# A change to a kernel

A Trainium2 kernel in raw Bass. Each change is traced through the code before it is run; then its result is given, and at the end why.

## The inputs

From the reference program:

~~~python
D_MODEL = 1024
BATCH = 1
SEQ = 512
DEPTH = 1
HEAD_DIM = 64
ROPE_THETA = 10000.0
EPS = 1e-6
GRID_W = 64
DIL_PAIRS = ((128, 1), (512, 4), (2048, 16))
N_GROUPS_A = len(DIL_PAIRS)
HEADS_PER_GROUP_A = 4
A_QBLOCK = 64
N_Q_HEADS_B = 8
N_KV_HEADS_B = 2
B_QBLOCK = 128
N_BRANCHES = 2
A_QKV_WIDTH = N_GROUPS_A * 3 * HEADS_PER_GROUP_A * HEAD_DIM
A_OUT_WIDTH = HEADS_PER_GROUP_A * HEAD_DIM
B_Q_WIDTH = N_Q_HEADS_B * HEAD_DIM
B_KV_WIDTH = 2 * N_KV_HEADS_B * HEAD_DIM
IN_WIDTH = A_QKV_WIDTH + B_Q_WIDTH + B_KV_WIDTH + N_BRANCHES * D_MODEL
N_EXPERTS = 64
N_EXPERT_GROUPS = 8
TOPK_GROUPS = 4
TOP_K = 8
EXPERT_FF = D_MODEL // 4
ROUTED_SCALE = 2.5
MOE_BLOCK = 128
kernel_name = 'hybrid_dilated_gqa2d_gated_moe_encoder'
_drawn_inputs = setup_inputs
def setup_inputs(seed: int = 0) -> dict:
    key = jax.random.key(seed)
    ks = jax.random.split(key, 20)
    def nrm(k, shape, scale):
        return jax.random.normal(k, shape, jnp.float32) * scale
    return {
        'x': nrm(ks[0], (BATCH, SEQ, D_MODEL), 1.0),
        'norm1_g': 1.0 + nrm(ks[1], (DEPTH, D_MODEL), 0.02),
        'w_in': nrm(ks[2], (DEPTH, D_MODEL, IN_WIDTH), D_MODEL ** -0.5),
        'q_norm_a': 1.0 + nrm(ks[3], (DEPTH, HEAD_DIM), 0.02),
        'k_norm_a': 1.0 + nrm(ks[4], (DEPTH, HEAD_DIM), 0.02),
        'q_norm_b': 1.0 + nrm(ks[5], (DEPTH, HEAD_DIM), 0.02),
        'k_norm_b': 1.0 + nrm(ks[6], (DEPTH, HEAD_DIM), 0.02),
        'w_branch_a': nrm(ks[7], (DEPTH, A_OUT_WIDTH, D_MODEL), A_OUT_WIDTH ** -0.5),
        'w_branch_b': nrm(ks[8], (DEPTH, B_Q_WIDTH, D_MODEL), B_Q_WIDTH ** -0.5),
        'w_out': nrm(ks[9], (DEPTH, D_MODEL, D_MODEL), D_MODEL ** -0.5),
        'norm2_g': 1.0 + nrm(ks[10], (DEPTH, D_MODEL), 0.02),
        'w_router': nrm(ks[11], (DEPTH, D_MODEL, N_EXPERTS), D_MODEL ** -0.5),
        'router_bias': nrm(ks[12], (DEPTH, N_EXPERTS), 0.01),
        'we_gate': nrm(ks[13], (DEPTH, N_EXPERTS, D_MODEL, EXPERT_FF), D_MODEL ** -0.5),
        'we_up': nrm(ks[14], (DEPTH, N_EXPERTS, D_MODEL, EXPERT_FF), D_MODEL ** -0.5),
        'we_down': nrm(ks[15], (DEPTH, N_EXPERTS, EXPERT_FF, D_MODEL), EXPERT_FF ** -0.5),
        'ws_gate': nrm(ks[16], (DEPTH, D_MODEL, EXPERT_FF), D_MODEL ** -0.5),
        'ws_up': nrm(ks[17], (DEPTH, D_MODEL, EXPERT_FF), D_MODEL ** -0.5),
        'ws_down': nrm(ks[18], (DEPTH, EXPERT_FF, D_MODEL), EXPERT_FF ** -0.5),
    }
def setup_inputs(seed=0):
    import zlib
    import numpy as np
    out = dict(_drawn_inputs(seed))
    spreads = {}
    factors = {'norm1_g': 2.899, 'k_norm_a': 3.505, 'q_norm_b': 8.0, 'k_norm_b': 3.285}
    for name, (base, spread) in spreads.items():
        noise = np.random.default_rng([zlib.crc32(name.encode()), seed]).standard_normal(out[name].shape)
        drawn = base * np.exp(spread * noise) if base else spread * noise
        out[name] = __import__('jax').numpy.asarray(drawn.astype(out[name].dtype))
    for name, factor in factors.items():
        out[name] = (out[name] * factor).astype(out[name].dtype)
    return out
~~~

## The kernel

This version passes the check below. Parts that the changes do not touch are left out, as marked.

~~~python
from contextlib import ExitStack
import numpy as np
import concourse.bass as bass
from concourse import mybir
F32 = mybir.dt.float32
BF16 = mybir.dt.bfloat16
I32 = mybir.dt.int32
ALU = mybir.AluOpType
ACT = mybir.ActivationFunctionType
AXIS = mybir.AxisListType
P = 128
S, D = 512, 1024
T = S // P
K = D // P
HD = 64
HALF = 512
# ... lines 17 to 23 left out
E, FF = 64, D // 4
# ... lines 25 to 28 left out
CAP = 96
BLOCKS = -(-S // CAP)
NOV = (S * TOPK) // (CAP + 1)
NSLOT = 3
SLOT = 3 * K * FF
QKV_CHUNKS = 6
L_GATE = QKV_CHUNKS
L_OUT = L_GATE + 4
L_SHARED = L_OUT + 2
# ... lines 38 to 56 left out
def host_constants():
# ... lines 58 to 73 left out
    ident = np.eye(P)
# ... lines 75 to 90 left out
def wait_for(eng, sem, n):
    if not isinstance(n, int) or n > 0:
        eng.wait_ge(sem, n)
class Steps:
    def __init__(self, eng, sem):
        self.eng, self.sem, self.n, self.at = eng, sem, 0, 0
    def done(self, ins):
        ins.then_inc(self.sem, 1)
        self.n += 1
        return self.n
    def wait(self):
        self.eng.wait_ge(self.sem, self.at + self.n)
def build(nc, a, out, xn2_rows, y_rows):
    ctx = ExitStack()
    with ctx:
        def sb(name, words, dt=F32):
            return ctx.enter_context(nc.sbuf_tensor(name, [P, words], dt))
        def sem(name):
            return ctx.enter_context(nc.semaphore(name))
        ring = sb("ring", NSLOT * SLOT)
        xs_t = sb("xs", T * D)
        xT_t = sb("xT", K * S)
        pairs_t = sb("pairs", NPAIR * S)
        v_t = sb("v", 3 * T * 256 + T * 128)
# ... lines 115 to 122 left out
        gain_t = sb("gains", 4 * HD + E)
        ps_t = ctx.enter_context(nc.psum_tensor("banks", [P, 8 * HALF], F32))
        def view(t, off, *shape):
            n = int(np.prod(shape))
            v = t[:, off:off + n]
            if len(shape) == 1:
                return v
            names = "abcd"[:len(shape)]
            return v.rearrange(f"p ({' '.join(names)}) -> p {' '.join(names)}",
                               **{c: s for c, s in zip(names[1:], shape[1:])})
        def bank(b, n=HALF, off=0):
            return ps_t[:, b * HALF + off:b * HALF + off + n]
        xs = view(xs_t, 0, T, D)
        xT = view(xT_t, 0, K, S)
        pairs = view(pairs_t, 0, NPAIR, S)
        merged = view(pairs_t, 0, T, D)
        x2T = view(pairs_t, T * D, K, S)
# ... lines 140 to 148 left out
        xnorm = [view(prob_t, i * D, D) for i in range(2)]
        yT = view(work_t, 0, 6, S)
        squares = [view(work_t, i * HALF, 8, HD) for i in range(2)]
        normed = [view(work_t, (2 + i) * HALF, 8, HD) for i in range(2)]
        turned = [view(work_t, (4 + i) * HALF, 8, HD) for i in range(2)]
        rotated = [view(work_t, (6 + i) * HALF, 8, HD) for i in range(2)]
        ident = misc_t[:, 0:P]
# ... lines 156 to 158 left out
        below_b, ones_b = bf_t[:, 0:P], bf_t[:, P:2 * P]
        g1c, g2c = view(small_t, 0, K), view(small_t, K, K)
# ... lines 161 to 167 left out
        gains = view(gain_t, 0, 4, HD)
        bias_b = view(gain_t, 4 * HD, E)
        row_t = sb("gain_row", 4 * HD + E)
        eps_c = small_t[:, 100:101]
        first_root = small_t[:, 101:102]
        gated = [view(v_t, i * HALF, HALF) for i in range(2)]
        gatedB = [view(v_t, (2 + i) * HALF, HALF) for i in range(2)]
        xg = [view(v_t, i * D, D) for i in range(3)]
        xgT = [view(xT_t, i * D, K, P)[:, :, 0:CAP] for i in range(3)]
        h_s = view(xT_t, 3 * D, FF)
        act_s = view(xT_t, 3 * D + FF, FF)
        hT_s = view(xT_t, 3 * D + 2 * FF, 2, P)
        y_s = [view(pairs_t, i * D, D) for i in range(3)]
        junk1 = view(work_t, 0, D)
# ... lines 182 to 187 stand in the diff
        repl = view(prob_t, 768, T, E)
        mask = view(prob_t, 1024, T, E)
        wts = view(prob_t, 1280, T, E)
        pos = view(prob_t, 1536, T, E)
# ... lines 192 to 204 left out
        cnt = view(work_t, 264, E)
        maskb = view(work_t, 512, T * E // 2).bitcast(BF16).rearrange("p (t e) -> p t e", t=T)
# ... lines 207 to 215 left out
        more_f = view(work_t, 1100, E)
# ... lines 217 to 221 left out
        ov_list = view(work_t, 1372, NOV + 1).bitcast(I32)
        ov_pos = view(work_t, 1424, T)
        ov_placed3 = view(work_t, 1432, 3)
        ov_num = view(work_t, 1443, 1)
        x_loaded = [sem(f"x_loaded{t}") for t in range(T)]
        first_loaded = sem("first_consts_loaded")
        second_loaded = sem("second_consts_loaded")
        row_loaded = sem("gain_row_loaded")
        rope_loaded = sem("rope_loaded")
        gains_ready = sem("gains_ready")
        tok_copied = sem("token_index_copied")
        dst_copied = sem("row_index_copied")
        ring_loaded = [sem(f"ring_loaded{i}") for i in range(NSLOT)]
        ones_ready = sem("ones_ready")
        gains_ps = sem("gains_broadcast_ps")
# ... lines 237 to 267 left out
        merged_turned = sem("merged_turned")
        mT_ready = sem("mT_ready")
        out_done = sem("out_done")
        h_ready = sem("h_ready")
        std2_ready = sem("std2_ready")
        xn2_ready = sem("xn2_ready")
# ... lines 274 to 279 stand in the diff
        pos_done = sem("pos_done")
        moving_ready = sem("moving_ready")
        onehot_ready = sem("onehot_ready")
        placed_done = sem("placed_done")
# ... lines 284 to 291 left out
        shared_added = sem("shared_added")
# ... lines 293 to 298 left out
        more_counted = sem("further_blocks_counted")
# ... lines 300 to 308 left out
        rows_loaded = [sem(f"rows_loaded{i}") for i in range(NSLOT)]
# ... lines 310 to 320 left out
        wr = wr_s[:, :].rearrange("p (k e) -> p k e", k=K)
        xn2_t = xn2_rows.rearrange("(p t) d -> p t d", t=T)
        y_tok = y_rows.rearrange("(p t c) d -> p t c d", t=T, c=TOPK)
        def slot(load):
            return ring[:, (load % NSLOT) * SLOT:(load % NSLOT + 1) * SLOT]
        def chunk_w(load):
            return slot(load)[:, 0:K * HALF].rearrange("p (k n) -> p k n", k=K)
        DMAS = {n: 2 if L_GATE <= n < L_OUT else 3 if n == L_SHARED else 1 for n in range(L_EXPERT)}
        landed, per_slot = {}, [0] * NSLOT
        for n in range(L_EXPERT):
            per_slot[n % NSLOT] += 16 * DMAS[n]
            landed[n] = per_slot[n % NSLOT]
        def wait_load(eng, n):
            eng.wait_ge(ring_loaded[n % NSLOT], landed[n])
        def expert_slot(ex):
            return (L_EXPERT + ex.c) % NSLOT
# ... lines 337 to 339 left out
        EXPERTS_IN_0 = sum((L_EXPERT + e) % NSLOT == 0 for e in range(E))
        def ffn_parts(s):
            w = ring[:, s * SLOT:(s + 1) * SLOT]
            return (w[:, 0:2 * K * FF].rearrange("p (s k f) -> p s k f", s=2, k=K),
                    w[:, 2 * K * FF:].rearrange("p (c d) -> p c d", c=2))
        NP = QKV_CHUNKS * T
        UNITS = []
        for r in range(T * HA):
            t, h = divmod(r, HA)
            UNITS += [("A", t, h), ("B", t, 2 * h), ("B", t, 2 * h + 1)]
        NU = len(UNITS)
        NM = 2 * 2 * T
# ... lines 352 to 357 stand in the diff
            sp.wait_ge(out_ready, u + 1)
            sp.dma_start(out_rows[:, t, half * HALF:(half + 1) * HALF],
                         xs[:, t, half * HALF:(half + 1) * HALF]).then_inc(out_stored, 16)
        def further_blocks(eng, body):
            eng.wait_ge(more_counted, 1)
            count = eng.value_load(ov_list[0:1, 0:1], min_val=0, max_val=NOV)
            with eng.If(count > 0):
                eng.wait_ge(more_listed, 1)
                with eng.Fori(0, count) as j:
                    body(j, eng.value_load(ov_list[0:1, bass.ds(j + 1, 1)], min_val=0, max_val=E - 1))
        @block.sync
        def _(sp):
            def load(n, dst, src):
                sp.dma_start(dst, src).then_inc(ring_loaded[n % NSLOT], 16)
            for t in range(T):
                sp.dma_start(xs[:, t, :], x_rows[:, t, :]).then_inc(x_loaded[t], 16)
                if t == 0:
                    sp.dma_start(misc_t[:, :], a["misc"]).then_inc(first_loaded, 16)
                    sp.dma_start(g1c, a["norm1_g"].rearrange("o (p k) -> (o p) k", k=K)).then_inc(first_loaded, 16)
# ... lines 377 to 383 left out
            for n in range(QKV_CHUNKS):
                if n >= NSLOT:
                    sp.wait_ge(proj_done, T * (n - NSLOT + 1))
                load(n, chunk_w(n), w_in[:, :, n * HALF:(n + 1) * HALF])
                if n == 0:
                    sp.dma_start(pairs_t[:, 0:4 * T * HD], a["rope"]).then_inc(rope_loaded, 16)
                if n == NSLOT - 1:
# ... lines 391 to 393 left out
                    ]:
                        sp.dma_start(dst, src).then_inc(second_loaded, 16)
            for i in range(4):
                half, br = i // 2, i % 2
                n = L_GATE + i
                if i < NSLOT:
                    sp.wait_ge(proj_done, T * (n - NSLOT + 1))
# ... lines 401 to 410 left out
            def load_ffn(n, gate, up, down, wait=True):
# ... lines 412 to 417 left out
            def store_xn2(t):
                sp.wait_ge(xn2_ready, t + 1)
                sp.dma_start(xn2_t[:, t, :], xnorm[t % 2]).then_inc(xn2_stored[t % 2], 16)
# ... lines 421 to 457 left out
            for u in range(NC):
                t, half = divmod(u, 2)
                if u < NSLOT:
                    sp.wait_ge(down_done, E + T)
                else:
                    sp.wait_ge(rows_summed, u - NSLOT + 1)
                sp.dma_start(ring[:, (u % NSLOT) * SLOT:(u % NSLOT) * SLOT + TOPK * HALF]
                             .rearrange("p (c d) -> p c d", c=TOPK),
                             y_tok[:, t, :, half * HALF:(half + 1) * HALF]).then_inc(rows_loaded[u % NSLOT], 16)
# ... lines 467 to 472 left out
        def _(act_e):
            act_e.wait_ge(ones_ready, 1)
            nc.scalar.activation(first_root, eps_c, ACT.Sqrt)
            for t in range(T):
                act_e.wait_ge(x_loaded[t], 16)
                nc.scalar.activation(junk1, xs[:, t, :], ACT.Square, accum_out=ssq[:, t:t + 1]).then_inc(act, 1)
                act_e.wait_ge(act, t + 1)
                nc.scalar.activation(std[:, t:t + 1], ssq[:, t:t + 1], ACT.Sqrt, bias=eps_c,
                                     scale=1.0 / D).then_inc(std1_ready, 1)
            def store_pairs(m):
                c, t = divmod(m, T)
                pr = CHUNKS[c]["pairs"]
                act_e.wait_ge(pairs_turned, m + 1)
                if m == 0:
                    act_e.wait_ge(tables_ready, 1)
# ... lines 488 to 490 left out
            for m in range(NP):
                c, t = divmod(m, T)
                act_e.wait_ge(proj_done, m + 1)
                wait_for(act_e, sums_ready, m - 1)
                nc.scalar.activation(squares[m % 2], bank(m % 4).rearrange("p (h d) -> p h d", d=HD),
                                     ACT.Square).then_inc(squares_ready, 1)
                for c0, n, (br, g) in CHUNKS[c]["value"]:
                    dst = vA[:, t, g, :] if br == "A" else vB[:, t, :]
                    nc.scalar.copy(dst, bank(m % 4, n, c0))
                act_e.wait_ge(sums_ready, m + 1)
                wait_for(act_e, normed_ready, m - 1)
                nc.scalar.activation(hstd[m % 2], hss[m % 2], ACT.Sqrt, bias=eps_c,
                                     scale=1.0 / HD).then_inc(hstd_ready, 1)
# ... lines 504 to 506 left out
            for n in range(NU + 1):
                if n < NU:
                    a_unit, i = n % 3 == 0, n % 3
                    act_e.wait_ge(max_ready, n + 1)
                    wait_for(act_e, probs_turned, n - 2)
                    nc.scalar.activation(prob[i], prob[i] if a_unit else bank(1 + i), ACT.Exp, bias=neg_max[i],
                                         accum_out=den[i]).then_inc(probs_ready, 1)
                if n >= 1:
                    m = n - 1
                    act_e.wait_ge(probs_turned, m + 1)
                    wait_for(act_e, pv_done, m - 2)
                    nc.scalar.copy(probT[m % 3][:, 0:4, :],
                                   bank(5 if m % 3 == 2 else 4).rearrange("p (j q) -> p j q", q=P)
                                   ).then_inc(probT_act, 1)
            for m in range(NM):
# ... lines 522 to 544 stand in the diff
                nc.scalar.activation(act_s[0:m], bank(2, FF)[0:m], ACT.Silu).then_inc(silu_ready, 1)
            def scale_rows(ex):
                act_e.wait_ge(down_done, ex.n + (T + 1))
                act_e.wait_ge(w_ready, ex.n + 1)
# ... lines 549 to 555 stand in the diff
                silu(T + c)
                scale_rows(Expert(c - 1))
            with act_e.Fori(0, LOOPS) as i:
                for j in range(3):
                    ex = Expert(LOOP0 + j, i)
                    silu(ex.n + T)
                    scale_rows(ex.next(-1))
            for c in range(LAST0, E):
                silu(T + c)
                scale_rows(Expert(c - 1))
            scale_rows(Expert(E - 1))
            def further(j, e):
                silu(j + (E + T))
                act_e.wait_ge(down_done, j + (E + T + 1))
                nc.scalar.activation(y_s[0][0:CAP], bank2(4)[0:CAP], ACT.Copy,
                                     scale=w_b[0:CAP, 0:1]).then_inc(y_scaled, 1)
            further_blocks(act_e, further)
        @block.vector
        def _(v):
# ... lines 575 to 579 left out
            def norm_rows(t, std_sem, std_c, rstd_c, waits):
# ... lines 581 to 585 left out
                return nc.vector.tensor_scalar(xnorm[t % 2], xs[:, t, :], rstd_c[:, t:t + 1], None, ALU.mult)
            def store_turned(t, src0, gain, dst):
                for h in range(2):
                    ins = nc.vector.tensor_tensor(
                        dst[:, 4 * h:4 * h + 4, t * P:(t + 1) * P],
                        bank(src0 + h).rearrange("p (j q) -> p j q", q=P),
                        spread(gain[:, 4 * h:4 * h + 4], 4, P), ALU.mult)
                return ins
            v.wait_ge(first_loaded, 16 * 2)
# ... lines 595 to 610 stand in the diff
                v.wait_ge(squares_ready, m + 1)
                nc.vector.tensor_reduce(hss[b], squares[b], AXIS.X, ALU.add).then_inc(sums_ready, 1)
                v.wait_ge(hstd_ready, m + 1)
                step.done(nc.vector.reciprocal(hrstd[b], hstd[b]))
                step.wait()
                wait_for(v, cos_done, m - 1)
                nc.vector.tensor_tensor(normed[b], bank(m % 4).rearrange("p (h d) -> p h d", d=HD),
                                        spread(hrstd[b], 8, HD), ALU.mult).then_inc(normed_ready, 1)
# ... lines 619 to 622 left out
                for kind, c0, n, o0, copies in CHUNKS[c]["norm"]:
                    blocks = 1 if kind in (QA, KA) else 2
                    hw = HD // (2 * blocks)
                    src = normed[b][:, c0 // HD:c0 // HD + n, :].rearrange("p h (b s x) -> p h b s x", b=blocks, s=2)
                    tab = sing[kind][:, t, :].rearrange("p (b s x) -> p b s x", b=blocks, s=2)
                    for cp in range(copies):
                        dst = turned[b][:, o0 + cp:o0 + cp + copies * (n - 1) + 1:copies, :].rearrange(
                            "p h (b s x) -> p h b s x", b=blocks, s=2)
                        for s_ in range(2):
                            if blocks == 1:
                                last = nc.vector.tensor_tensor(
                                    dst[:, :, 0, s_, :], src[:, :, 0, 1 - s_, :],
                                    tab[:, 0, s_, :].unsqueeze(1).to_broadcast([P, n, hw]), ALU.mult)
                            else:
                                last = nc.vector.tensor_tensor(
                                    dst[:, :, :, s_, :], src[:, :, :, 1 - s_, :],
                                    tab[:, :, s_, :].unsqueeze(1).to_broadcast([P, n, blocks, hw]), ALU.mult)
# ... lines 640 to 643 left out
                nc.vector.tensor_tensor(rotated[b][:, 0:heads, :], rotated[b][:, 0:heads, :],
                                        turned[b][:, 0:heads, :], ALU.add).then_inc(rotated_ready, 1)
            for n in range(NU + 3):
                if n < NU:
# ... lines 648 to 650 left out
                    if br == "A":
                        wait_for(v, probs_turned, n - 2)
                        if n == 0:
                            v.wait_ge(second_loaded, 16 * 3)
# ... lines 655 to 661 left out
                        nc.vector.tensor_scalar(neg_max[0], pmax[0], pmax[1], -1.0,
                                                ALU.max, ALU.mult).then_inc(max_ready, 1)
                    else:
                        wait_for(v, probs_ready, n - 2)
                        nc.vector.tensor_reduce(neg_max[i], bank(1 + i), AXIS.X, ALU.max,
                                                negate=True).then_inc(max_ready, 1)
                if 1 <= n <= NU:
# ... lines 669 to 673 left out
                    nc.vector.tensor_scalar(prob[i], prob[i], rden[i], None, ALU.mult).then_inc(probs_scaled, 1)
# ... lines 675 to 687 left out
            for m in range(NM):
                hb, t = divmod(m, T)
                half, br = divmod(hb, 2)
                v.wait_ge(gated_ready, m + 1)
                if br == 0:
                    dst = merged[:, t, half * HALF:(half + 1) * HALF]
                else:
                    i = half * T + t
# ... lines 696 to 713 stand in the diff
                v.wait_ge(scores_ready, 1)
                for i in range(2):
                    v.wait_ge(xn2_stored[i], 16 * (T // 2))
                step.done(nc.vector.tensor_tensor(sel, scores, bias_b.unsqueeze(1).to_broadcast([P, T, E]), ALU.add))
                nc.vector.memset(gs16, MASKED)
                nc.vector.memset(low_ones, 1.0)
                step.done(nc.vector.memset(low, 1.0))
                step.wait()
                for t in range(T):
                    for g in range(EG):
                        ins = nc.vector.max(out=m8[:, t, g, :], in_=sel[:, t, 8 * g:8 * g + 8])
                step.done(ins)
                step.wait()
                step.done(nc.vector.tensor_tensor(gs16[:, :, 0:EG], m8[:, :, :, 0], m8[:, :, :, 1], ALU.add))
                step.wait()
            def route_b():
                for t in range(T):
                    ins = nc.vector.max(out=gm8[:, t, :], in_=gs16[:, t, :])
                step.done(ins)
                step.wait()
                step.done(nc.vector.memset(gm8[:, :, TOPG:8], MASKED))
                step.wait()
                for t in range(T):
                    ins = nc.vector.match_replace(out=gr16[:, t, :], in_to_replace=gm8[:, t, :],
                                                  in_values=gs16[:, t, :], imm_value=2 * MASKED)
                step.done(ins)
                step.wait()
                step.done(nc.vector.tensor_tensor(gmask, gr16[:, :, 0:EG], gs16[:, :, 0:EG], ALU.not_equal))
                step.wait()
                nc.vector.tensor_scalar(gpen, gmask, -MASKED, MASKED, ALU.mult, ALU.add)
                step.done(nc.vector.tensor_tensor(group(selm), group(sel),
                                                  gmask.unsqueeze(3).to_broadcast([P, T, EG, 8]), ALU.mult))
                step.wait()
                step.done(nc.vector.tensor_tensor(group(selm), group(selm),
                                                  gpen.unsqueeze(3).to_broadcast([P, T, EG, 8]), ALU.add))
                step.wait()
                for t in range(T):
                    ins = nc.vector.max(out=top8[:, t, :], in_=selm[:, t, :])
                step.done(ins)
                step.wait()
                for t in range(T):
                    ins = nc.vector.match_replace(out=repl[:, t, :], in_to_replace=top8[:, t, :],
                                                  in_values=selm[:, t, :], imm_value=3 * MASKED)
                step.done(ins)
                step.wait()
                step.done(nc.vector.tensor_tensor(mask, repl, selm, ALU.not_equal))
                step.wait()
                nc.vector.tensor_copy(maskb, mask).then_inc(mask_ready, 1)
            def route_c():
                step.done(nc.vector.tensor_tensor(wts, scores, mask, ALU.mult))
                step.wait()
                step.done(nc.vector.tensor_reduce(wsum, wts, AXIS.X, ALU.add))
                step.wait()
                step.done(nc.vector.reciprocal(wrec, wsum))
                step.wait()
                step.done(nc.vector.tensor_scalar(wrec, wrec, ROUTED_SCALE, None, ALU.mult))
                for t in range(T):
                    ins = nc.vector.tensor_tensor_scan(rank[:, t, :], low[:, t, :], mask[:, t, :], 0.0,
                                                       ALU.mult, ALU.add)
                step.done(ins)
                step.wait()
                nc.vector.tensor_tensor(rank, rank, mask, ALU.subtract)
                step.done(nc.vector.tensor_tensor(wts, wts, spread(wrec, T, E), ALU.mult))
                step.wait()
            def route_d():
                for t in range(T):
                    nc.vector.tensor_copy(moving[:, t, :, 0:6],
                                          place_parts[:, t, :].unsqueeze(1).to_broadcast([P, E, 6]))
                step.done(nc.vector.tensor_copy(moving[:, :, :, 6], wts))
                step.wait()
                nc.vector.tensor_tensor(moving[:, :, :, 3], moving[:, :, :, 3], rank, ALU.add)
                step.done(nc.vector.tensor_tensor(low, wts, moving[:, :, :, 6], ALU.subtract))
                step.wait()
                step.done(nc.vector.tensor_copy(moving[:, :, :, 7], low))
                step.wait()
                step.done(nc.vector.tensor_tensor(tmp_w, low, moving[:, :, :, 7], ALU.subtract))
                step.wait()
                step.done(nc.vector.tensor_copy(moving[:, :, :, 8], tmp_w))
                step.wait()
                step.done(nc.vector.tensor_scalar(pos, mask, -4096.0, 4096.0, ALU.mult, ALU.add))
                step.wait()
                v.wait_ge(pos_done, 1)
                nc.vector.tensor_tensor(pos, pos, bank(7, T * E).rearrange("p (t e) -> p t e", e=E),
                                        ALU.add)
                nc.vector.tensor_copy(cnt, bank(7, E, T * E)).then_inc(moving_ready, 1)
            def product(u, m=CAP):
                v.wait_ge(silu_ready, u + 1)
                wait_for(v, hid_turned, u)
                nc.vector.tensor_tensor(h_s[0:m], act_s[0:m], bank(2, FF, FF)[0:m], ALU.mult).then_inc(hid_ready, 1)
            def store_hidT(u, m=CAP):
                v.wait_ge(hid_turned, u + 1)
                wait_for(v, down_done, u)
                nc.vector.tensor_copy(hT_s[:, :, 0:m], bank(3, FF).rearrange("p (c q) -> p c q", q=P)[:, :, 0:m]
                                      ).then_inc(hidT_ready, 1)
# ... lines 808 to 832 stand in the diff
                wait_for(v, placed_done, ex.n - 2)
                nc.vector.tensor_tensor(onehot[ex.buf], slot_row[:, 0:CAP].unsqueeze(1).to_broadcast([P, T, CAP]),
                                        pos[:, :, bass.ds(ex.n, 1)].to_broadcast([P, T, CAP]),
                                        ALU.is_equal).then_inc(onehot_ready, 1)
            def store_places(ex):
                v.wait_ge(placed_done, ex.n + 1)
                nc.vector.tensor_reduce(slots(placed[:, bass.ds(ex.n, 1), :]).rearrange("p o c -> p (o c)"),
                                        slots(bank(6, 9)).rearrange("p (c j) -> p c j", j=3), AXIS.X, ALU.add
                                        ).then_inc(parts_summed, 1)
# ... lines 842 to 854 stand in the diff
                for h in range(2):
                    ins = nc.vector.tensor_tensor(
                        xgT[ex.buf][:, 4 * h:4 * h + 4, :],
                        bank(h).rearrange("p (j q) -> p j q", q=P)[:, :, 0:CAP],
                        spread(g2c[:, 4 * h:4 * h + 4], 4, CAP), ALU.mult)
# ... lines 860 to 867 left out
            product(T)
            def turn(ex):
                if ex.i is not None or ex.c + 1 < E:
                    store_gT(ex.next(1))
                store_hidT(ex.n + (T - 1))
                ahead = ex.i is not None or ex.c + AHEAD < E
                if ahead:
                    one_hot(ex.next(AHEAD))
                slot_weight(ex)
                product(ex.n + T)
                if ahead:
                    store_places(ex.next(AHEAD))
# ... lines 880 to 887 left out
            def list_further():
# ... lines 889 to 911 left out
                nc.vector.tensor_copy(ov_list[:, 1:NOV + 1], ov_e).then_inc(more_listed, 1)
            def further(j, e):
# ... lines 914 to 927 left out
                nc.vector.tensor_scalar(slots(dst_b[:, 0:1]), slots(ov_placed3[:, 1:2]), float(AWAY), None,
                                        ALU.add).then_inc(ov_indexed, 1)
# ... lines 930 to 944 left out
            for u in range(NC):
                t, half = divmod(u, 2)
                v.wait_ge(rows_loaded[u % NSLOT], 16 * (u // NSLOT + 1))
# ... lines 948 to 952 left out
                x_part = xs[:, t, half * HALF:(half + 1) * HALF]
                nc.vector.tensor_tensor(x_part, x_part, red, ALU.add).then_inc(out_ready, 1)
        @block.gpsimd
        def _(g):
            g.wait_ge(rope_loaded, 16)
            g.wait_ge(gains_ready, 1)
            for kind in range(4):
                cos_r, sin_r = rope_raw[2 * (kind // 2)], rope_raw[2 * (kind // 2) + 1]
                blocks = 1 if kind in (QA, KA) else 2
                hw = HD // (2 * blocks)
                nc.gpsimd.tensor_tensor(cosg[kind], cos_r, gains[:, kind, :].unsqueeze(1).to_broadcast([P, T, HD]),
                                        ALU.mult)
                for b in range(blocks):
                    for s_ in range(2):
                        o, i = (2 * b + s_) * hw, (2 * b + 1 - s_) * hw
                        last = nc.gpsimd.tensor_tensor(
                            sing[kind][:, :, o:o + hw], sin_r[:, :, o:o + hw],
                            gains[:, kind, i:i + hw].unsqueeze(1).to_broadcast([P, T, hw]), ALU.mult)
            last.then_inc(tables_ready, 1)
            g.wait_ge(tables_ready, 1)
            for m in range(NP):
                c, t = divmod(m, T)
# ... lines 975 to 977 left out
                for kind, c0, n, o0, copies in CHUNKS[c]["norm"]:
                    for cp in range(copies):
                        last = nc.gpsimd.tensor_tensor(
                            rotated[b][:, o0 + cp:o0 + cp + copies * (n - 1) + 1:copies, :],
                            normed[b][:, c0 // HD:c0 // HD + n, :],
                            cosg[kind][:, t, :].unsqueeze(1).to_broadcast([P, n, HD]), ALU.mult)
                last.then_inc(cos_done, 1)
            for i in range(2 * T):
                half, t = divmod(i, T)
                g.wait_ge(product_ready, (2 * half + 1) * T + t + 1)
                part = merged[:, t, half * HALF:(half + 1) * HALF]
# ... lines 989 to 994 stand in the diff
            step.wait()
            for i in range(2):
                g.wait_ge(xn2_stored[i], 16 * (T // 2))
            last_token, last_row = g.to_reg(S - 1), g.to_reg(S * TOPK - 1)
# ... lines 999 to 1053 left out
        def _(pe):
            mm, turn_to = nc.tensor.matmul, nc.tensor.transpose
            pe.wait_ge(ones_ready, 1)
            def turn_rows(rows, b0, m=P):
                for k in range(K):
                    ins = turn_to(bank(b0 + k // 4, m, (k % 4) * P), rows[0:m, k:D:K], ident[0:m, 0:m])
                return ins
            pe.wait_ge(first_loaded, 16 * 2)
            for t in range(T):
                pe.wait_ge(xn_ready, t + 1)
                wait_for(pe, xT_ready, t - 1)
                turn_rows(xnorm[t % 2], 2 * (t % 2)).then_inc(xn_turned, 1)
                if t == 1:
                    pe.wait_ge(row_loaded, 16 * 5)
                    mm(bank(7, 4 * HD + E), ones_t[0:1, :], row_t[0:1, :], start=True, stop=True).then_inc(gains_ps, 1)
            def turn_pairs(m):
# ... lines 1070 to 1072 left out
                if m == 0:
                    pe.wait_ge(gains_ready, 1)
# ... lines 1075 to 1117 left out
            def weigh(n):
# ... lines 1119 to 1133 left out
                for j, val in enumerate(vals):
                    ins = mm(bank(7 if br == "A" else 6, P)[r:r + HD], val, probT[n % 3][:, j, :],
# ... lines 1136 to 1147 left out
            for m in range(NM):
                hb, t = divmod(m, T)
                half, br = divmod(hb, 2)
# ... lines 1151 to 1155 left out
                for k in range(K):
                    mm(bank(bg), xT[:, k, t * P:(t + 1) * P], chunk_w(n)[:, k, :], start=(k == 0), stop=(k == K - 1))
                if m == 0:
                    pe.wait_ge(yT_a_ready, T * HA // 2)
                    pe.wait_ge(yT_b_ready, T * HB // 2)
                wb = slot(n)[:, K * HALF:]
                js = range(0, 2) if br == 0 else range(2, 6)
                for j in js:
# ... lines 1164 to 1199 stand in the diff
                for k in range(K):
                    ins = mm(bank(2)[0:m].rearrange("p (s f) -> p s f", s=2), lhs(k), w[:, :, k, :],
                             start=(k == 0), stop=(k == K - 1))
                ins.then_inc(gu_done, 1)
            def turn_hidden(u, m=CAP):
                pe.wait_ge(hid_ready, u + 1)
                wait_for(pe, hidT_ready, u)
                for c in range(2):
                    ins = turn_to(bank(3, m, c * P), h_s[0:m, c:FF:2], ident[0:m, 0:m])
                ins.then_inc(hid_turned, 1)
            def down(u, s, m=CAP):
                pe.wait_ge(hidT_ready, u + 1)
                _, w = ffn_parts(s)
                for half in range(2):
                    for c in range(2):
# ... lines 1215 to 1241 stand in the diff
                for t in range(T):
# ... lines 1243 to 1252 stand in the diff
                turn_rows(xg[ex.buf], 0, CAP).then_inc(g_turned, 1)
            def expert_gate_up(ex):
                wait_expert(pe, ex)
                pe.wait_ge(gT_ready, ex.n + 1)
                gate_up(ex.n + T, lambda k: xgT[ex.buf][:, k, :], expert_slot(ex))
            def expert_down(ex):
                if isinstance(ex.n, int) and ex.n == 0:
                    pe.wait_ge(shared_added, T)
                else:
                    pe.wait_ge(y_scaled, ex.n)
                down(ex.n + T, expert_slot(ex))
# ... lines 1264 to 1266 left out
            def turn(ex):
                if ex.i is not None or ex.c + 1 < E:
                    turn_gathered(ex.next(1))
                turn_hidden(ex.n + (T - 1))
                expert_gate_up(ex)
                if ex.i is not None or ex.c + AHEAD < E:
                    place(ex.next(AHEAD))
# ... lines 1274 to 1283 left out
            def further(j, e):
# ... lines 1285 to 1290 left out
                turn_rows(xg[0], 0, CAP).then_inc(g_turned, 1)
# ... lines 1292 to 1316 left out
~~~

## The check

Each version is built for the chip and then run in the instruction-level simulator with its race detector on. The run must end, and the outputs must be finite and agree with the reference within bounds. A version can fail by a data race, a semaphore race, a deadlock, NaN or inf, wrong values, a read of memory that it has not written, or a refusal by the build. The simulator fills memory that was never written with NaN and refuses most reads of bytes that still belong to an earlier tile.

## Change 1, to the kernel above

~~~diff
--- before.py
+++ after.py
@@ -182,6 +182,7 @@
         junk2 = view(v_t, 2 * D, D)
         def bank2(b):
             return ps_t[:, b * HALF:(b + 2) * HALF]
+        logitsT = view(v_t, 0, S)
         scores = view(prob_t, 0, T, E)
         sel = view(prob_t, 256, T, E)
         selm = view(prob_t, 512, T, E)
@@ -274,6 +275,8 @@
         xn2_stored = [sem(f"xn2_stored{i}") for i in range(2)]
         x2_turned = sem("x2_turned")
         x2T_ready = sem("x2T_ready")
+        router_done = sem("router_done")
+        logitsT_ready = sem("logitsT_ready")
         logits_done = sem("logits_done")
         scores_ready = sem("scores_ready")
         mask_ready = sem("mask_ready")
@@ -352,6 +355,7 @@
         NC = 2 * T
         LOOP0, LOOPS = 4, (E - 8) // 3
         LAST0 = LOOP0 + 3 * LOOPS
+        AHEAD = 4
         block = ctx.enter_context(nc.Block())
         def store_out(sp, u):
             t, half = divmod(u, 2)
@@ -522,23 +526,21 @@
                 act_e.wait_ge(gate_done, m + 1)
                 wait_for(act_e, product_ready, m - 1)
                 nc.scalar.activation(gated[m % 2], bank(4 + 2 * (m % 2)), ACT.Sigmoid).then_inc(gated_ready, 1)
+            def store_merged(t):
+                act_e.wait_ge(merged_turned, t + 1)
+                for h in range(2):
+                    ins = nc.scalar.copy(xT[:, 4 * h:4 * h + 4, t * P:(t + 1) * P],
+                                         bank(2 + h).rearrange("p (j q) -> p j q", q=P))
+                ins.then_inc(mT_ready, 1)
+            store_merged(0)
             for t in range(T):
-                act_e.wait_ge(merged_turned, t + 1)
-                b = 2 * (t % 2)
-                nc.scalar.copy(xT[:, 0:4, t * P:(t + 1) * P], bank(b).rearrange("p (j q) -> p j q", q=P))
-                nc.scalar.copy(xT[:, 4:8, t * P:(t + 1) * P],
-                               bank(b + 1).rearrange("p (j q) -> p j q", q=P)).then_inc(mT_ready, 1)
-            for t in range(T):
+                if t + 1 < T:
+                    store_merged(t + 1)
                 act_e.wait_ge(h_ready, 2 * t + 2)
                 nc.scalar.activation(junk2, xs[:, t, :], ACT.Square, accum_out=ssq2[:, t:t + 1]).then_inc(act, 1)
                 act_e.wait_ge(act, T + t + 1)
                 nc.scalar.activation(std2[:, t:t + 1], ssq2[:, t:t + 1], ACT.Sqrt, bias=eps_c,
                                      scale=1.0 / D).then_inc(std2_ready, 1)
-            act_e.wait_ge(logits_done, 1)
-            for i in range(2):
-                act_e.wait_ge(xn2_stored[i], 16 * (T // 2))
-            nc.scalar.activation(scores, bank(7, T * E).rearrange("p (t e) -> p t e", e=E),
-                                 ACT.Sigmoid).then_inc(scores_ready, 1)
             def silu(u, m=CAP):
                 act_e.wait_ge(gu_done, u + 1)
                 wait_for(act_e, hid_ready, u)
@@ -549,7 +551,15 @@
                 wait_for(act_e, scattered[ex.buf], 16 * ex.third)
                 nc.scalar.activation(y_s[ex.buf][0:CAP], bank2(4)[0:CAP], ACT.Copy,
                                      scale=w_b[0:CAP, ex.buf:ex.buf + 1]).then_inc(y_scaled, 1)
-            for u in range(T):
+            silu(0, P)
+            act_e.wait_ge(router_done, T)
+            nc.scalar.copy(logitsT[0:E], bank(7)[0:E]).then_inc(logitsT_ready, 1)
+            act_e.wait_ge(logits_done, 1)
+            for i in range(2):
+                act_e.wait_ge(xn2_stored[i], 16 * (T // 2))
+            nc.scalar.activation(scores, bank(6, T * E).rearrange("p (t e) -> p t e", e=E),
+                                 ACT.Sigmoid).then_inc(scores_ready, 1)
+            for u in range(1, T):
                 silu(u, P)
             silu(T)
             for c in range(1, LOOP0):
@@ -595,16 +605,15 @@
             nc.vector.tensor_copy(below_b, below_f)
             nc.vector.memset(ones_b, 1.0)
             for t in range(T + 1):
-                if t == 2:
-                    v.wait_ge(gains_ps, 1)
-                    for i, f in enumerate((0.125, 1.0, 0.125, 1.0)):
-                        nc.vector.tensor_scalar(gains[:, i, :], bank(7, HD, i * HD), f, None, ALU.mult)
-                    nc.vector.tensor_copy(bias_b, bank(7, E, 4 * HD)).then_inc(gains_ready, 1)
                 if t < T:
                     norm_rows(t, std1_ready, std, rstd, [(xn_turned, t - 1)]).then_inc(xn_ready, 1)
                 if t >= 1:
                     v.wait_ge(xn_turned, t)
                     store_turned(t - 1, 2 * ((t - 1) % 2), g1c, xT).then_inc(xT_ready, 1)
+            v.wait_ge(gains_ps, 1)
+            for i, f in enumerate((0.125, 1.0, 0.125, 1.0)):
+                nc.vector.tensor_scalar(gains[:, i, :], bank(7, HD, i * HD), f, None, ALU.mult)
+            nc.vector.tensor_copy(bias_b, bank(7, E, 4 * HD)).then_inc(gains_ready, 1)
             for m in range(NP):
                 c, t = divmod(m, T)
                 b = m % 2
@@ -696,18 +705,18 @@
                     wait_for(v, merged_ready, i - 1)
                     dst = gatedB[i % 2]
                 nc.vector.tensor_tensor(dst, gated[m % 2], bank(5 + 2 * (m % 2)), ALU.mult).then_inc(product_ready, 1)
-            for o in range(2 * T):
-                t, half = divmod(o, 2)
-                v.wait_ge(out_done, o + 1)
-                x_part = xs[:, t, half * HALF:(half + 1) * HALF]
-                nc.vector.tensor_tensor(x_part, x_part, bank(4 + o % 4), ALU.add).then_inc(h_ready, 1)
-            for t in range(T + 1):
+            for t in range(T + 2):
                 if t < T:
+                    for half in range(2):
+                        o = 2 * t + half
+                        v.wait_ge(out_done, o + 1)
+                        x_part = xs[:, t, half * HALF:(half + 1) * HALF]
+                        nc.vector.tensor_tensor(x_part, x_part, bank(4 + o % 3), ALU.add).then_inc(h_ready, 1)
                     norm_rows(t, std2_ready, std2, rstd2,
                               [(x2_turned, t - 1), (xn2_stored[t % 2], 16 * (t // 2))]).then_inc(xn2_ready, 1)
-                if t >= 1:
-                    v.wait_ge(x2_turned, t)
-                    store_turned(t - 1, 2 * ((t - 1) % 2), g2c, x2T).then_inc(x2T_ready, 1)
+                if t >= 2:
+                    v.wait_ge(x2_turned, t - 1)
+                    store_turned(t - 2, 0, g2c, x2T).then_inc(x2T_ready, 1)
             def group(x):
                 return x.rearrange("p t (g e) -> p t g e", e=8)
             def route_a():
@@ -808,25 +817,18 @@
             def add_shared(u):
                 v.wait_ge(down_done, u + 1)
                 nc.vector.tensor_tensor(xs[:, u, :], xs[:, u, :], bank2(4), ALU.add).then_inc(shared_added, 1)
-            for u, part in enumerate((route_a, route_b, route_c, route_d)):
-                if u == 0:
-                    part()
-                product(u, P)
-                if u >= 1:
-                    add_shared(u - 1)
-                    part()
-                store_hidT(u, P)
-            add_shared(T - 1)
-            v.wait_ge(moving_ready, 1)
-            step.done(nc.vector.tensor_scalar(more_f, cnt, float(CAP), None, ALU.is_gt))
-            for q in range(2, BLOCKS):
-                step.wait()
-                step.done(nc.vector.scalar_tensor_tensor(out=more_f, in0=cnt, scalar=float(CAP * q), in1=more_f,
-                                                         op0=ALU.is_gt, op1=ALU.add))
-            step.wait()
-            step.done(nc.vector.tensor_reduce(ov_num, more_f, AXIS.X, ALU.add))
-            step.wait()
-            nc.vector.tensor_copy(ov_list[:, 0:1], ov_num).then_inc(more_counted, 1)
+            product(0, P)
+            store_hidT(0, P)
+            route_a()
+            product(1, P)
+            add_shared(0)
+            store_hidT(1, P)
+            route_b()
+            product(2, P)
+            add_shared(1)
+            route_c()
+            store_hidT(2, P)
+            route_d()
             def slots(x):
                 return x[0:CAP]
             def one_hot(ex):
@@ -842,13 +844,26 @@
                 v.wait_ge(parts_summed, ex.n + 1)
                 nc.vector.tensor_scalar(slots(placed_i[:, bass.ds(ex.n, 1), :]), slots(placed[:, bass.ds(ex.n, 1), 0:2]),
                                         float(AWAY), None, ALU.add).then_inc(index_ready, 1)
-            AHEAD = 4
+            v.wait_ge(moving_ready, 1)
             for c in range(3):
                 one_hot(Expert(c))
+            product(3, P)
+            add_shared(2)
             for c in range(AHEAD + 1):
                 store_places(Expert(c))
                 if c + 3 < AHEAD + 1:
                     one_hot(Expert(c + 3))
+            store_hidT(3, P)
+            add_shared(3)
+            step.done(nc.vector.tensor_scalar(more_f, cnt, float(CAP), None, ALU.is_gt))
+            for q in range(2, BLOCKS):
+                step.wait()
+                step.done(nc.vector.scalar_tensor_tensor(out=more_f, in0=cnt, scalar=float(CAP * q), in1=more_f,
+                                                         op0=ALU.is_gt, op1=ALU.add))
+            step.wait()
+            step.done(nc.vector.tensor_reduce(ov_num, more_f, AXIS.X, ALU.add))
+            step.wait()
+            nc.vector.tensor_copy(ov_list[:, 0:1], ov_num).then_inc(more_counted, 1)
             def store_gT(ex):
                 v.wait_ge(g_turned, ex.n + 1)
                 wait_for(v, gu_done, ex.n + (T - 2))
@@ -989,6 +1004,7 @@
                 nc.gpsimd.tensor_tensor(part, part, gatedB[i % 2], ALU.add).then_inc(merged_ready, 1)
             step = Steps(g, pool)
             g.wait_ge(std2_ready, T)
+            g.wait_ge(logits_done, 1)
             for b in range(3):
                 last = nc.gpsimd.memset(xg[b], 0.0)
             step.done(last)
@@ -1164,36 +1180,42 @@
                     ins = mm(bank(bg + 1), yT[:, j, t * P:(t + 1) * P], wb[:, (j - js[0]) * HALF:(j - js[0] + 1) * HALF],
                              start=(j == js[0]), stop=(j == js[-1]))
                 ins.then_inc(gate_done, 1)
+            def project_out(t):
+                pe.wait_ge(mT_ready, t + 1)
+                for half in range(2):
+                    o = 2 * t + half
+                    if t == 0:
+                        wait_load(pe, L_OUT + half)
+                    wait_for(pe, h_ready, o - 2)
+                    for k in range(K):
+                        ins = mm(bank(4 + o % 3), xT[:, k, t * P:(t + 1) * P], chunk_w(L_OUT + half)[:, k, :],
+                                 start=(k == 0), stop=(k == K - 1))
+                    ins.then_inc(out_done, 1)
+            def turn_x2(t):
+                pe.wait_ge(xn2_ready, t + 1)
+                wait_for(pe, x2T_ready, t)
+                turn_rows(xnorm[t % 2], 0).then_inc(x2_turned, 1)
+            def router(t):
+                pe.wait_ge(x2T_ready, t + 1)
+                if t == 0:
+                    pe.wait_ge(second_loaded, 16 * 3)
+                for k in range(K):
+                    ins = mm(bank(7, P, t * P)[0:E], wr[:, k, :], x2T[:, k, t * P:(t + 1) * P],
+                             start=(k == 0), stop=(k == K - 1))
+                ins.then_inc(router_done, 1)
             for t in range(T + 1):
                 if t < T:
                     pe.wait_ge(merged_ready, T + t + 1)
-                    wait_for(pe, mT_ready, t - 1)
-                    turn_rows(merged[:, t, :], 2 * (t % 2)).then_inc(merged_turned, 1)
+                    wait_for(pe, mT_ready, t)
+                    turn_rows(merged[:, t, :], 2).then_inc(merged_turned, 1)
                 if t == 1:
                     pe.wait_ge(product_ready, NM)
                 if t >= 1:
-                    pe.wait_ge(mT_ready, t)
-                    for half in range(2):
-                        o = 2 * (t - 1) + half
-                        if t == 1:
-                            wait_load(pe, L_OUT + half)
-                        wait_for(pe, h_ready, o - 3)
-                        for k in range(K):
-                            ins = mm(bank(4 + o % 4), xT[:, k, (t - 1) * P:t * P], chunk_w(L_OUT + half)[:, k, :],
-                                     start=(k == 0), stop=(k == K - 1))
-                        ins.then_inc(out_done, 1)
-            for t in range(T):
-                pe.wait_ge(xn2_ready, t + 1)
-                wait_for(pe, x2T_ready, t - 1)
-                turn_rows(xnorm[t % 2], 2 * (t % 2)).then_inc(x2_turned, 1)
-            pe.wait_ge(x2T_ready, T)
-            pe.wait_ge(h_ready, 2 * T)
-            pe.wait_ge(second_loaded, 16 * 3)
-            for t in range(T):
-                for k in range(K):
-                    ins = mm(bank(7, E, t * E), x2T[:, k, t * P:(t + 1) * P], wr[:, k, :],
-                             start=(k == 0), stop=(k == K - 1))
-            ins.then_inc(logits_done, 1)
+                    project_out(t - 1)
+                if t >= 2:
+                    turn_x2(t - 2)
+                if t >= 3:
+                    router(t - 3)
             def gate_up(u, lhs, s, m=CAP):
                 wait_for(pe, hid_ready, u)
                 w, _ = ffn_parts(s)
@@ -1215,27 +1237,6 @@
                         ins = mm(bank(4 + half)[0:m], hT_s[:, c, 0:m], w[:, c, half * HALF:(half + 1) * HALF],
                                  start=(c == 0), stop=(c == 1))
                 ins.then_inc(down_done, 1)
-            wait_load(pe, L_SHARED)
-            s = L_SHARED % NSLOT
-            for u in range(T):
-                if u >= 1:
-                    turn_hidden(u - 1, P)
-                gate_up(u, lambda k: x2T[:, k, u * P:(u + 1) * P], s, P)
-                if u == T - 1:
-                    pe.wait_ge(mask_ready, 1)
-                    for t in range(T):
-                        mm(bank(7, E, t * E), below_b, maskb[:, t, :], start=True, stop=(t == 0))
-                        for q in range(t):
-                            mm(bank(7, E, t * E), ones_b, maskb[:, q, :], start=False, stop=(q == t - 1))
-                    for t in range(T):
-                        ins = mm(bank(7, E, T * E), ones_b, maskb[:, t, :], start=(t == 0), stop=(t == T - 1))
-                    ins.then_inc(pos_done, 1)
-                if u >= 1:
-                    wait_for(pe, shared_added, u - 1)
-                    down(u - 1, s, P)
-            turn_hidden(T - 1, P)
-            pe.wait_ge(shared_added, T - 1)
-            down(T - 1, s, P)
             def place(ex):
                 pe.wait_ge(onehot_ready, ex.n + 1)
                 wait_for(pe, parts_summed, ex.n)
@@ -1243,10 +1244,45 @@
                     ins = mm(bank(6, 9)[0:CAP], onehot[ex.buf][:, t, :], moving_flat[:, t, bass.ds(ex.n * 9, 9)],
                              start=(t == 0), stop=(t == T - 1))
                 ins.then_inc(placed_done, 1)
-            AHEAD = 4
+            wait_load(pe, L_SHARED)
+            s = L_SHARED % NSLOT
+            def shared_gate_up(u):
+                gate_up(u, lambda k: x2T[:, k, u * P:(u + 1) * P], s, P)
+            def shared_down(u):
+                wait_for(pe, shared_added, u)
+                down(u, s, P)
+            pe.wait_ge(mT_ready, T)
+            shared_gate_up(0)
+            turn_x2(T - 1)
+            router(T - 2)
+            turn_hidden(0, P)
+            router(T - 1)
+            pe.wait_ge(h_ready, 2 * T)
+            pe.wait_ge(logitsT_ready, 1)
+            for t in range(T):
+                ins = turn_to(bank(6, E, t * E), logitsT[0:E, t * P:(t + 1) * P], ident[0:E, 0:E])
+            ins.then_inc(logits_done, 1)
+            shared_gate_up(1)
+            shared_down(0)
+            turn_hidden(1, P)
+            shared_gate_up(2)
+            shared_down(1)
+            pe.wait_ge(mask_ready, 1)
+            for t in range(T):
+                mm(bank(7, E, t * E), below_b, maskb[:, t, :], start=True, stop=(t == 0))
+                for q in range(t):
+                    mm(bank(7, E, t * E), ones_b, maskb[:, q, :], start=False, stop=(q == t - 1))
+            for t in range(T):
+                ins = mm(bank(7, E, T * E), ones_b, maskb[:, t, :], start=(t == 0), stop=(t == T - 1))
+            ins.then_inc(pos_done, 1)
+            turn_hidden(2, P)
+            shared_gate_up(3)
             pe.wait_ge(moving_ready, 1)
             for c in range(AHEAD + 1):
                 place(Expert(c))
+            shared_down(2)
+            turn_hidden(3, P)
+            shared_down(3)
             def turn_gathered(ex):
                 pe.wait_ge(gathered[ex.buf], 16 * (ex.third + 1))
                 wait_for(pe, gT_ready, ex.n)
~~~

### Trace

1. The hunks, in diff order.
 - `logitsT` is added at `v_t` words 0..511, the bytes of `gated[0]` and of the first half of `xg[0]`.
 - Semaphores `router_done` and `logitsT_ready` are added, and `AHEAD = 4` moves earlier.
 - ACT: `store_merged` reads banks 2 and 3 only and runs one tile ahead. The scores block moves behind `silu(0, P)`, reads bank 6, and gains a copy of bank 7 to `logitsT`. The shared silu loop starts at 1.
 - DVE: the gains block moves behind the first norm loop. The h additions merge into the second norm loop, with banks `4 + o % 3` and `store_turned` two tiles behind.
 - DVE: the route/shared loop is unrolled, and `product(3)`, `add_shared(2)`, `store_hidT(3)`, `add_shared(3)` and the `more_f` count are spread around `one_hot`/`store_places`.
 - GpSimd: a wait on `logits_done` is added before the `xg` memsets.
 - PE: `project_out`, `turn_x2` and `router` become interleaved helpers. The shared loop is unrolled, with the five `place` calls between `shared_gate_up(3)` and `shared_down(2)`.

2. Is `logitsT` free when ACT writes it? The last use of `gated[0]` is DVE's product at m = NM-2. PE holds `pe.wait_ge(product_ready, NM)` before `project_out(0)`, and ACT reaches the copy only after `router_done` = 4, which follows that. The next writer is the GpSimd memset of `xg[0]`, now behind `g.wait_ge(logits_done, 1)`, whose increment sits on the last transpose that reads `logitsT`. Both ends are ordered.

3. Shapes and operands of the new router. `wr[:, k, :]` is [128, 64], the moving x2T slice is [128, 128], and the output `bank(7, P, t * P)[0:E]` is [64, 128]. Four of these fill 512 columns, one bank. Each group finishes before the next one's `start=True` clears bits, so no open sum is lost; the Trainium skill (PSUM) states that the clear spares data. The copy reads only `[0:E]`, all written. The transposes take [64, 128] to [128, 64] at `t * E` in bank 6, which matches the `(t e)` view ACT reads.

4. Is bank 6 free for those transposes? `project_out` uses banks 4,5,6,4,5,6,4,5 for o = 0..7. Output o reuses the bank of o-3, and `wait_for(pe, h_ready, o - 2)` says o-3 has been added. Before the transposes stands `pe.wait_ge(h_ready, 2 * T)`. Bank 7 is reused for positions only after `logitsT_ready`, so ACT has read it. Banks 4 and 5 for `shared_down(0)` are covered by the same h_ready wait.

5. Gains move: DVE waits `gains_ps` after the loop. PE signals it at t = 1 without needing gains, and the printed line `g.wait_ge(gains_ready, 1)` on GpSimd precedes their use. Nothing in the norm loop waits for gains. No cycle here.

6. Can the interleaved projection loop stall? PE t=0 turns merged 0; ACT makes mT 1. PE t=1 turns merged 1 after mT 1, then does o=0,1. DVE adds these (h 2), ACT has done `store_merged(1)` and gives std2 1, and DVE gives xn2 1. PE t=2 turns merged 2 (mT 2), does o=2,3 (h at least 1), and turns x2 tile 0. PE t=3 needs mT 3, which ACT gives at its t=1 before waiting on h 4. It then does o=4,5 and `turn_x2(1)` needs x2T 1. DVE at t=2 has out_done 6, std2 3 (ACT has stored merged 3, since that turn is already issued) and x2_turned 1, so x2T 1 arrives. PE t=4 does o=6,7; `turn_x2(2)` needs x2T 2, given by DVE t=3 after x2_turned 2. This part progresses on the printed lines; the sync engine's place for `store_xn2` calls is left out.

7. Tail of that phase. `shared_gate_up(0)` writes bank 2 after mT = T. `turn_x2(3)` needs x2T 3, from DVE t=4. `turn_hidden(0)` needs hid_ready 1, from `product(0)` after silu(0); ACT runs silu(0) before waiting `router_done`, so no circle forms. `router(3)` needs x2T 4, from DVE t=5, which precedes `product(0)`. `h_s` and `act_s` alias xT words at 3*D and up, but DVE has seen out_done 8 and ACT has seen h_ready 8, so the projection's reads are over.

8. Middle of the shared chain. PE: gate_up(1), down(0) gives down_done 1, turn_hidden(1), gate_up(2), down(1) gives down_done 2. DVE: route_a, product(1), `add_shared(0)` on down_done 1, store_hidT(1), route_b, product(2), `add_shared(1)` on down_done 2, route_c. PE's position matmuls wait for `mask_ready`, raised at the end of route_b. store_hidT(2) needs hid_turned 3, which PE gives after the position matmuls. route_d then waits `pos_done`, already issued, and raises `moving_ready`. All satisfied.

9. What happens where `place` meets `add_shared(2)`? DVE's stream after route_d is: `one_hot` for 0, 1, 2 (onehot_ready 3), `product(3, P)`, `add_shared(2)`, and only then `store_places(Expert(0))`. `product(3)` passes: gate_up(3) is issued before the places, and hid_turned 3 holds. `add_shared(2)` runs `v.wait_ge(down_done, u + 1)`, that is down_done at least 3.

10. Who supplies the third down_done? PE alone, in `down`. So far it has issued shared_down(0) and (1), value 2. Its next items are `shared_gate_up(3)`, `pe.wait_ge(moving_ready, 1)`, then `for c in range(AHEAD + 1): place(Expert(c))` for c = 0..4, and only afterwards `shared_down(2)`.

11. Can PE pass the five places first? place(0) needs onehot_ready 1 and a zero parts_summed wait: it runs. place(1) needs onehot_ready 2 and `wait_for(pe, parts_summed, ex.n)` with n = 1. `parts_summed` is incremented in `store_places`, which DVE reaches only after `add_shared(2)`. So PE stands at place(1) for parts_summed 1, while DVE stands for down_done 3. Each is waiting on work behind the other's wait.

12. Does any other line release it? Even were the parts_summed wait absent, place(3) wants onehot_ready 4, and `one_hot(Expert(3))` comes after `store_places(0)`. ACT has finished silu(3) and goes on to expert work needing gu_done 5; GpSimd increments neither semaphore in the printed lines, and its expert work needs later indices. The `Expert` class is not printed, but `pe.wait_ge(y_scaled, ex.n)` and `ex.n == 0` for the first one fit n = c. Issue order within each stream is fixed, so no schedule escapes.

13. Remaining places, briefly. The `more_f` count reads `cnt` behind `moving_ready`, but sits past the stall. The scores write into `prob_t` keeps its `xn2_stored` waits and follows `logits_done`, after PE's last xnorm read. No race was found before the stall.

14. The standing fault is the cycle PE at place(1) on `parts_summed`, DVE at `add_shared(2)` on `down_done`. It is met on every schedule, and nothing met earlier fails on the printed lines. The forecast is that the run stops with both engines waiting for ever.

Verdict before the run: it deadlocks (chance of passing: 3 in 100).

### Result

The version deadlocked.

~~~text
DeadlockException: Deadlock detected!
simulate(): machine quiescent with 26 timeline(s) still parked — deadlock:
  core 0 I-113: parked on SemWait { wait: SyncWait { sync_type: semaphore, id: 173, ant_name: Some("down_done"), wait_mode: sem_ge_imm, wait_value: Some(4), wait_reg: None }, receive_overhead_ns: 0 }
  core 0 I-2121: parked on SemWait { wait: SyncWait { sync_type: semaphore, id: 173, ant_name: Some("down_done"), wait_mode: sem_ge_imm, wait_value: Some(3), wait_reg: None }, receive_overhead_ns: 7 }
  core 0 I-2760: parked on SemWait { wait: SyncWait { sync_type: semaphore, id: 167, ant_name: Some("index_ready"), wait_mode: sem_ge_imm, wait_value: Some(1), wait_reg: None }, receive_overhead_ns: 35 }
[cut]
~~~

## Trying a fix

Steps 9 to 11 found this cycle. The message's `down_done` value 3 fits `add_shared(2)`. Value 4 and `index_ready` 1 likely park followers; the cut list hides the rest. `shared_down(2)` must precede the places: its inputs are ready there, and DVE's order can stay.

~~~diff
--- before.py
+++ after.py
@@ -1278,8 +1278,8 @@
             turn_hidden(2, P)
             shared_gate_up(3)
+            shared_down(2)
             pe.wait_ge(moving_ready, 1)
             for c in range(AHEAD + 1):
                 place(Expert(c))
-            shared_down(2)
             turn_hidden(3, P)
             shared_down(3)
~~~

`shared_down(2)` needs `hidT_ready` 3 and `shared_added` 2, both given before `route_d`. It raises `down_done` to 3, so `add_shared(2)` passes and each `store_places` answers a `place`. `shared_down(3)` then finds `hidT_ready` 4 and `shared_added` 3. Banks 4 and 5 stay apart from bank 6. The main risk is an overlap in left-out views, since `route_d` and `one_hot` now run before `product(3, P)`; this leaves passing likely but not sure. Chance of passing: 87 in 100.

The patched version passed the check.

The pass confirms that the cycle is gone and that no overlap in the left-out views, the risk the forecast named, was reported; the patched version was not run on a chip. The patch cures the fault by reordering PE's own stream. It gives up the change's placing of the five `place` calls ahead of `shared_down(2)`. Moving `add_shared(2)` behind the `store_places` loop on DVE would be another place to mend.

## Why change 1 failed

The Trainium skill (The Big Picture) states that each engine has its own instruction stream and that only semaphores synchronize the streams. It follows that two waits never end when each needs an increment that its partner issues only after the partner's own wait; that cycle is in the code. Before the change both streams agreed: PE ran its last shared `down(T - 1, s, P)` ahead of every `place`, and DVE ran `add_shared(T - 1)` ahead of every `store_places`. The skill lists unsatisfiable waits as a cause of hangs, so a chip would hang too (not run).

The trace in hindsight. The forecast of a deadlock was right, and steps 9 to 11 decided it. Since DVE reached `add_shared(2)`, the progress claims of steps 6 to 8 are settled for this run, among them step 6's doubt about the unprinted `store_xn2` calls. Steps 11 and 12 rested on the unprinted `Expert` class for n = c; the parked wait for `index_ready` 1 agrees with it, while the wait for 3 comes from `u + 1` and does not test it. The trace named no second fault, and the pass of the patched version showed none.

To carry over. When a change moves a batch of waiting operations ahead of another on one engine, as the `place` calls moved ahead of `shared_down(2)`, compare the partner engine's order and check that each wait's increment does not lie behind a wait that needs the batch to finish.
